# A change to a kernel

A Trainium2 kernel in Tile. Each change is traced through the code before it is run; then its result is given, and at the end why.

## The inputs

From the reference program:

~~~python
D_MODEL = 2048
BATCH = 1
SEQ = 256
DEPTH = 1
HEAD_DIM = 64
N_MIXERS = 4
HEADS_PER_MIXER = 8
GROUP_WIDTH = HEADS_PER_MIXER * HEAD_DIM
MIX_WIDTH = N_MIXERS * GROUP_WIDTH
N_HEADS_TOTAL = N_MIXERS * HEADS_PER_MIXER
SCALE = HEAD_DIM ** -0.5
REL_BUCKETS = 32
REL_MAX_DIST = 2048
DILATED_CONFIGS = ((128, 1), (512, 4), (2048, 16))
SWA_WINDOW = 128
SWA_KV_HEADS = 2
MOBA_BLOCK = 256
MOBA_TOPK = 3
NSA_KV_HEADS = 2
NSA_CMP_BLOCK = 32
NSA_CMP_STRIDE = 16
NSA_CMP_HIDDEN = 128
NSA_SLC_BLOCK = 64
NSA_SLC_TOPN = 16
NSA_WINDOW = 512
BAND_BLOCK = 128
QUERY_CHUNK = 64
N_EXPERTS = 16
N_EXPERT_GROUPS = 4
TOPK_GROUPS = 1
TOPK_EXPERTS = 2
D_EXPERT = 512
NORM_EPS = 1e-6
NEG_INF = -1e30
KV_B = SWA_KV_HEADS * HEAD_DIM
KV_D = NSA_KV_HEADS * HEAD_DIM
IN_COLS = sum(IN_SIZES)
kernel_name = "hybrid_parallel_heads_moe"
_drawn_inputs = setup_inputs
def setup_inputs(seed: int = 0) -> dict:
    key = jax.random.key(seed)
    ks = jax.random.split(key, 24)
    f32 = jnp.float32
    def nrm(k, shape, sc):
        return jax.random.normal(k, shape, f32) * sc
    D, E, F = D_MODEL, N_EXPERTS, D_EXPERT
    cin = NSA_CMP_BLOCK * HEAD_DIM
    return {
        "x": nrm(ks[0], (BATCH, SEQ, D), 1.0),
        "c": nrm(ks[1], (BATCH, D), 1.0),
        "rel_bias": nrm(ks[2], (REL_BUCKETS, N_HEADS_TOTAL), 0.5),
        "router_w": nrm(ks[3], (D, E), D ** -0.5),
        "router_bias": nrm(ks[4], (E,), 0.01),
        "norm1_g": 1.0 + nrm(ks[5], (DEPTH, D), 0.02),
        "norm2_g": 1.0 + nrm(ks[6], (DEPTH, D), 0.02),
        "ada_w": nrm(ks[7], (DEPTH, D, 6 * D), 0.3 * D ** -0.5),
        "ada_b": nrm(ks[8], (DEPTH, 6 * D), 0.02),
        "w_in": nrm(ks[9], (DEPTH, D, IN_COLS), D ** -0.5),
        "nsa_pe_k": nrm(ks[10], (DEPTH, NSA_CMP_BLOCK, HEAD_DIM), 0.5),
        "nsa_pe_v": nrm(ks[11], (DEPTH, NSA_CMP_BLOCK, HEAD_DIM), 0.5),
        "nsa_cmp_w1_k": nrm(ks[12], (DEPTH, cin, NSA_CMP_HIDDEN), cin ** -0.5),
        "nsa_cmp_w2_k": nrm(ks[13], (DEPTH, NSA_CMP_HIDDEN, HEAD_DIM), NSA_CMP_HIDDEN ** -0.5),
        "nsa_cmp_w1_v": nrm(ks[14], (DEPTH, cin, NSA_CMP_HIDDEN), cin ** -0.5),
        "nsa_cmp_w2_v": nrm(ks[15], (DEPTH, NSA_CMP_HIDDEN, HEAD_DIM), NSA_CMP_HIDDEN ** -0.5),
        "sinks": nrm(ks[16], (DEPTH, HEADS_PER_MIXER), 0.5),
        "mix_norm_g": 1.0 + nrm(ks[17], (DEPTH, N_MIXERS, GROUP_WIDTH), 0.02),
        "w_out": nrm(ks[18], (DEPTH, MIX_WIDTH, D), MIX_WIDTH ** -0.5),
        "exp_w_gate": nrm(ks[19], (DEPTH, E, D, F), D ** -0.5),
        "exp_w_up": nrm(ks[20], (DEPTH, E, D, F), D ** -0.5),
        "exp_w_down": nrm(ks[21], (DEPTH, E, F, D), F ** -0.5),
        "final_g": 1.0 + nrm(ks[22], (D,), 0.02),
    }
def setup_inputs(seed=0):
    import zlib
    import numpy as np
    out = dict(_drawn_inputs(seed))
    spreads = {}
    factors = {'norm1_g': 8.0,
     'norm2_g': 5.009,
     'nsa_pe_k': 5.829,
     'nsa_cmp_w2_k': 2.691,
     'sinks': 35.458,
     'mix_norm_g': 8.0,
     'final_g': 8.109}
    for name, (base, spread) in spreads.items():
        noise = np.random.default_rng([zlib.crc32(name.encode()), seed]).standard_normal(out[name].shape)
        drawn = base * np.exp(spread * noise) if base else spread * noise
        out[name] = __import__('jax').numpy.asarray(drawn.astype(out[name].dtype))
    for name, factor in factors.items():
        out[name] = (out[name] * factor).astype(out[name].dtype)
    return out
~~~

## The kernel

This version passes the check below. Parts that the changes do not touch are left out, as marked.

~~~python
import math
from contextlib import ExitStack
import ml_dtypes
import numpy as np
import concourse.bass as bass
import concourse.tile as tile
from concourse import mybir
from concourse._compat import with_exitstack
F32 = mybir.dt.float32
F32R = mybir.dt.float32r
BF = mybir.dt.bfloat16
I32 = mybir.dt.int32
# ... lines 13 to 16 left out
D = 2048
S = 256
KC = D // 128
NE = 16
NP = NE // 2
F = 512
CAP = 64
VEC = {(n, h) for n in ("sc2", "sh2", "g2") for h in range(2)}
TAIL = ("g1",)
# ... lines 26 to 28 left out
MIX = {"A": 0, "B": 1, "C": 2, "D": 3}
UNIT = 1024
TCARGS = {"schedule_with_timeline_sim": True}
NEARLY = 5
SIXTH = 6
ATAG = "ada"
RING = 11
LATE = 3
# ... lines 37 to 45 stand in the diff
HIGH = 0
PACE = {"D": 0, "C": 0.65, "A": 0.5, "B": 0.8}
FRONT = -0.1
AHEAD = 5
W1AT = (1, 3)
COMPAT = (3, 4, 4, 5, 6, 7, 7, 8)
GUORDER = [(c, g) for c in range(6) for g in range(2)] + [(6, 0), (7, 0), (6, 1), (7, 1)]
def shape_constants():
# ... lines 54 to 79 left out
    selm = np.zeros((128, 128), np.float32)
    selm[::32, :] = 1.0
# ... lines 82 to 87 left out
    low = np.broadcast_to(np.tril(np.ones((4, 4), np.float32), -1).reshape(1, 16), (128, 16))
    consts = np.concatenate(
        [ident, upper, selm, sel32, ok.reshape(128, 32), cadd.reshape(128, 32), iota, low], axis=1)
    return {"k_line": line, "k_extra": extra, "k_const": np.ascontiguousarray(consts.astype(np.float32))}
class Stream:
# ... lines 93 to 106 left out
    def pump(self):
        while self.free and self.pos < len(self.units):
            key, load = self.units[self.pos]
            self.pos += 1
            if key is None:
# ... lines 112 to 121 left out
    def done(self, key):
        slot = self.live.pop(key)[1]
        slot[3] -= 1
        if not slot[3] and slot[2]:
            self.free.append(tuple(slot[:3]))
# ... lines 127 to 129 left out
    ctx: ExitStack, tc: tile.TileContext,
    x, ada_w, ada_b, w_in, w1k, w1v, w_out, exp_w_gate, exp_w_up, exp_w_down, final_g,
    pack_rows, pack_rows2, pack_cols, k_line, k_extra, k_const, out,
):
    nc = tc.nc
    V, A, P, G = nc.vector, nc.scalar, nc.tensor, nc.gpsimd
    mm = nc.tensor.matmul
# ... lines 137 to 151 stand in the diff
    gateT = exp_w_gate[0].rearrange("e (c p i) f -> p c e (i f)", p=128, i=2)
    upT = exp_w_up[0].rearrange("e (c p i) f -> p c e (i f)", p=128, i=2)
    downT = exp_w_down[0].rearrange("e (f p) n -> p e f n", p=128)
    def ada_units(col, key, n, kn):
        def mk(u):
            return lambda t: nc.sync.dma_start(
                t.rearrange("p (k n) -> p k n", k=kn), adaT[:, kn * u:kn * u + kn, col:col + n])
# ... lines 159 to 164 left out
    wtiles += [("B", "kb", 0, 2048), ("B", "q", 0, 1536), ("B", "q", 1, 1792)]
# ... lines 166 to 212 left out
    acol = {"sh1": 0, "sc1": 2048, "g1": 4096, "sh2": 6144, "sc2": 8192, "g2": 10240}
# ... lines 214 to 222 left out
    for j in range(8):
# ... lines 224 to 227 left out
        if j % 2:
            units.append(win_units(4)[j // 2])
        elif j:
            units.append(win_units(SIXTH)[j // 2 - 1])
    nw = len(wtiles)
    wkeys = [u[0] for i in range(NEARLY, nw) for u in win_units(i)[3 * (i == SIXTH):]]
    blocks = [k for nm in ("sc2", "g1", "sh2", "g2") if nm not in TAIL for k in ada_blocks(nm)]
# ... lines 235 to 238 left out
    for n, key in enumerate(wkeys):
        order.append(("w",) + key)
# ... lines 241 to 243 left out
        while fi < len(akeys) and fi < (f + FRONT * f * (1 - f)) * len(akeys):
            order.append(("a",) + akeys[fi])
            fi += 1
    order += [("a",) + k for k in akeys[fi:]]
    for it in order:
        if it[0] == "w":
            units.append(win_units(it[1][1])[it[2]])
        elif it[0] == "w1":
            units.append(w1_units(it[1], {"k": w1k, "v": w1v}[it[1]])[it[2]])
        else:
            units.append(ada_block(it[1])[it[2]])
# ... lines 255 to 257 left out
    for i in range(32):
        order2.append(("o",) + opieces[i])
        while fi < len(akeys2) and fi < 1.2 * i + AHEAD:
            order2.append(("a",) + akeys2[fi])
            fi += 1
    order2 += [("a",) + k for k in akeys2[fi:]]
    for it in order2:
        units.append(wout_units(it[1])[it[2]] if it[0] == "o" else ada_block(it[1])[it[2]])
# ... lines 266 to 269 left out
    const = ctx.enter_context(tc.tile_pool(name="const", bufs=1, side="left"))
    psum = ctx.enter_context(tc.tile_pool(name="psum", bufs=1, space=PSUM))
    ring1 = ctx.enter_context(tc.tile_pool(name="ring1", bufs=1, side="left", reuse_waits="tile"))
    tp = ctx.enter_context(tc.tile_pool(name="tp", bufs=1, side="left", reuse_waits="tile"))
    attn_ctx = ctx.enter_context(ExitStack())
    attp = attn_ctx.enter_context(tc.tile_pool(name="attp", bufs=1, side="left", reuse_waits="tile"))
    spl_ctx = ctx.enter_context(ExitStack())
    spl = spl_ctx.enter_context(tc.tile_pool(name="spl", bufs=1, side="right", reuse_waits="tile"))
    h_ctx = ctx.enter_context(ExitStack())
    hp = h_ctx.enter_context(tc.tile_pool(name="hp", bufs=1, side="right", reuse_waits="tile"))
    def ps(tag, shape, name=None, dt=F32):
        return psum.tile(shape, dt, name=name or tag, tag=tag, bufs={"mm": 2, "S": 2, "PT": 2}.get(tag, 1))
# ... lines 282 to 284 left out
    ident = const.tile([128, 128], F32, name="ident")
    nc.sync.dma_start(ident, k_const[:, 0:128])
    kc = const.tile([128, 432], F32, name="kc")
# ... lines 288 to 292 left out
    pkc = const.tile([128, 280], F32, name="pkc")
# ... lines 294 to 300 left out
    upper, selm, sel32 = kc[:, 0:128], kc[:, 128:256], kc[:, 256:288]
# ... lines 302 to 310 left out
    ones = const.tile([128, 128], F32, name="ones")
    V.memset(ones, 1.0)
    def small(shape, name, dt=F32, bufs=2):
        return const.tile(shape, dt, name=name, tag=name, bufs=bufs)
    def rsqrt(dst, v, n, newton=True):
        s = small([128, n], f"rs_s{n}")
# ... lines 317 to 320 left out
        r = small([128, n], f"rs_r{n}")
        V.reciprocal(r, s)
        t = small([128, n], f"rs_t{n}")
# ... lines 324 to 327 left out
    rT = const.tile([128, 128], F32, name="rT")
# ... lines 329 to 331 left out
    cT = const.tile([128, 16], F32, name="cT")
    A.activation(cT, pt[:, 0:16], AF.Silu)
    abT, g1n = rT[:, 16:112], rT[:, 112:128]
    cB = const.tile([128, 16, 32], F32, name="cB")
# ... lines 336 to 338 left out
    gT = const.tile([128, 64], F32, name="gT")
# ... lines 340 to 344 left out
    abP = const.tile([128, 3, 16], F32, name="abP")
# ... lines 346 to 351 left out
    permuted(abP[:, 0, :].unsqueeze(2), abT[:, 48:64].unsqueeze(2), 1, "PT")
    permuted(abP[:, 1, :].unsqueeze(2), abT[:, 64:80].unsqueeze(2), 1, "PT")
    permuted(abP[:, 2, :].unsqueeze(2), g2n.unsqueeze(2), 1, "PT")
    nsink = const.tile([128, 8], F32, name="nsink")
# ... lines 356 to 368 left out
    ssx = const.tile([128, 8], F32, name="ssx")
    vx = const.tile([128, 2], F32, name="vx")
    rx = const.tile([128, 2], F32, name="rx")
    rxb = attp.tile([128, 256], F32, name="rxb", tag="rb", bufs=1)
    xT = attp.tile([128, KC, 256], F32, name="xT", tag="oT")
    def norm1():
# ... lines 375 to 377 left out
                A.activation(junk, x0[t][:, 512 * q:512 * q + 512], AF.Square, accum_out=ssx[:, 4 * t + q:4 * t + q + 1])
        V.tensor_reduce(vx, ssx[:].rearrange("p (t q) -> p t q", t=2), AX.X, OP.add)
        V.tensor_scalar(vx, vx, 1.0 / D, EPS, OP.mult, OP.add)
        rsqrt(rx, vx[:], 2)
        pt = ps("S", [128, 256])
        for t in range(2):
            dg = small([128, 128], "dg", bufs=2)
            V.tensor_scalar(dg, ident, rx[:, t:t + 1], None, OP.mult)
            mm(pt[:, 128 * t:128 * t + 128], ones[:], dg[:], start=True, stop=True)
        V.tensor_copy(rxb, pt)
    def ada_acc(key, us, acc, kn, width):
        if acc is None:
            acc = ps("ada", [128, width])
        bt = Batch()
        for u in us[::-1]:
            w = stream.get((key, u)).rearrange("p (k n) -> p k n", k=kn)
            for kk in range(kn):
                k = kn * u + kk
                j = k % 4
                bt(mm, acc[32 * j:32 * j + 32, :], cB[:, k, :], w[:, kk, :],
                   start=k < 4, stop=k >= KC - 4, tile_position=(0, 32 * j))
        for u in us:
            stream.done((key, u))
        if kn * (us[-1] + 1) < KC:
            return acc
        ev = small([128, 512], "ada_ev", bufs=1)
        A.copy(ev[:, 0:width], acc)
        return ev
    def ada_acc_v(key, u, acc):
        w = stream.get((key, u))
        if acc is None:
            acc = const.tile([128, 1024], F32, name="ada_v", tag="ada_v")
            V.tensor_scalar(acc, w, cT[:, 0:1], None, OP.mult)
        else:
            V.scalar_tensor_tensor(acc, w, cT[:, u:u + 1], acc[:], OP.mult, OP.add)
        stream.done((key, u))
        return acc
    def ada_cols(ev, n, dst, off, gain=None, one=None, tag="PT", bias=None):
        pc = ps(tag, [128, n, 32], name="ada_c")
        if bias is None:
            blocks = ev[:, 0:128 * n].rearrange("p (k j i) -> p j k i", j=4, i=32)
            out_ = lambda j: pc[32 * j:32 * j + 32]
        else:
            blocks = ev[:, 0:128 * n].rearrange("p (c j i two) -> p j c two i", j=4, i=32, two=2)
            out_ = lambda j: pc[32 * j:32 * j + 32].rearrange("p (c two) i -> p c two i", two=2)
        for j in range(4):
            mm(out_(j), selm[:, 0:32] if one is None else one, blocks[:, j],
               start=True, stop=True, tile_position=(0, 32 * j))
        V.transpose(ev[:, 0:32 * n], pc[:].rearrange("p k i -> p (k i)"))
        V.tensor_tensor(dst, ev[:, 0:32 * n].rearrange("p (k i) -> p k i", i=32)[:, :, 0],
                        abT[:, off:off + n] if bias is None else bias, OP.add)
        if gain is not None:
            V.tensor_tensor(dst, dst, gain, OP.mult)
    def spread(cols, dst):
        pr = ps("PT", [128, 4, 128], name="ada_r")
        for i in range(4):
            dg = small([128, 128], "dg", bufs=2)
            V.tensor_scalar(dg, ident, cols[:, i:i + 1], None, OP.mult)
            mm(pr[:, i, :], ones[:], dg[:], start=True, stop=True)
        A.copy(dst, pr[:].rearrange("p i n -> p (i n)"))
    A1 = const.tile([128, KC], F32, name="A1")
    B1 = const.tile([128, KC], F32, name="B1")
    A2 = const.tile([128, KC], F32, name="A2")
    B2 = const.tile([128, KC], F32, name="B2")
    g2c = const.tile([128, KC], F32, name="g2c")
    Hh = hp.tile([128, KC, 256], F32R, name="Hh")
    Hl = hp.tile([128, KC, 256], F32R, name="Hl")
    T = {m: (attp if m == "B" else tp).tile([128, 8, 256], F32, name="T" + m, tag="T" + m) for m in "ABCD"}
    def bias_tiles(i):
        pb = ps("S", [128, 16, 32])
        for u in range(16):
            s0 = 255 - (16 * i + u)
            mm(pb[:, u, :], line[:, s0:s0 + 128], tabs[:], start=True, stop=True)
        for m, n in MIX.items():
            o = T[m][:, :, 16 * i:16 * i + 16].rearrange("p h u -> p u h")
            (A.copy if (i + n) % 2 else V.tensor_copy)(o, pb[:, :, 8 * n:8 * n + 8])
    def three(o, wh, wl, hh, hl, first, last, wstat):
# ... lines 455 to 465 stand in the diff
    def bank(tag):
        b = ps(tag, [128, 2, 256], name="acc")
        mm(b[:].rearrange("p c n -> p (c n)"), zero[:, 0:128], zero[:], start=True, stop=False)
        return b
    def halves(w, tag="whi", tag2="wlo", pool=None):
        bufs = 2 if tag == "v" else SPLITS
        with tc.high_priority(offset=HIGH):
# ... lines 473 to 477 left out
    early = [bank(tag) for tag in ("mm", "mm", "PT", "PT", "S", "pv")]
# ... lines 479 to 511 left out
    for j in range(8):
        ev = None
        for u in range(4):
            ev = ada_acc(("sc1", j), [u], ev, 4, 256)
# ... lines 516 to 521 left out
        ada_cols(ev, 2, A1[:, 2 * j:2 * j + 2], 16 + 2 * j, g1n[:, 2 * j:2 * j + 2], tag=ATAG)
        early_split(2 * j)
        ev = None
        for u in range(4):
            ev = ada_acc(("sh1", j), [u], ev, 4, 256)
        bias_tiles(2 * j + 1)
        ada_cols(ev, 2, B1[:, 2 * j:2 * j + 2], 2 * j, tag=ATAG)
# ... lines 529 to 538 left out
        elif j:
# ... lines 540 to 553 left out
    for i, (m, kind, j, col) in enumerate(wtiles):
        if i < NEARLY:
            continue
        if kind == "g":
            pieces.append((i, 0))
# ... lines 559 to 562 left out
        key = (("w", pieces[n][0]), pieces[n][1])
# ... lines 564 to 567 left out
    evacuated = set()
    def piece_mms(n):
        i, u = pieces[n]
        m, kind, j, col = wtiles[i]
        if kind == "g":
            w = stream.get((("w", i), 0))[:, 0:384].rearrange("p (k n) -> p k n", k=KC)
            o = ps("mm", [128, 256], name="gacc")
# ... lines 575 to 581 left out
            G.memset(gs, 0.0)
            for j in range(4):
                A.copy(gs[32 * j:32 * j + 24], o[32 * j:32 * j + 24, :])
            gp = ps("PT", [128, 2, 24], name="gp")
# ... lines 586 to 593 left out
            acc_banks[i] = ps("mm", [128, 2, 256], name="acc")
        opened = None
        for cc in range(2):
            o = acc_banks[i][:, cc, :]
            for kk in range(4):
                k = 4 * u + kk
                last = k == KC - 1 and cc == 1
                first = k == 0 and cc == 0 and i != SIXTH
                if kind == "v":
                    ts = slice(128 * cc, 128 * cc + 128)
                    ins = three(o, hv[:, kk, :], lv[:, kk, :], Hh[:, k, ts], Hl[:, k, ts], first, last, False)
                else:
                    wh = hv[:, kk, 128 * cc:128 * cc + 128]
                    wl = lv[:, kk, 128 * cc:128 * cc + 128]
                    ins = three(o, wh, wl, Hh[:, k, :], Hl[:, k, :], first, last, True)
                if k == 0:
                    if first:
                        opened = ins
                    elif cc == 1 and opened is not None:
                        behind(ins, opened)
        if u == 3:
            evac(i)
    def transposed_v(vT, dst):
        pv = ps("PT", [128, 2, 128], name="vtr")
        for t in range(2):
            P.transpose(pv[:, t, :], vT[:, 128 * t:128 * t + 128], ident)
        V.tensor_copy(dst, pv[:])
    def evac(i):
        m, kind, j, col = wtiles[i]
        evacuated.add((m, kind, j))
# ... lines 624 to 631 left out
        elif kind == "k":
# ... lines 633 to 636 left out
        elif kind == "v":
# ... lines 638 to 641 left out
        elif kind == "kdc":
            for nm, bb in (("k", b[0]), ("v", b[1])):
                q["c" + nm] = attp.tile([128, 256], F32, name="dc" + nm, tag="dc" + nm)
                (A.copy if nm == "k" else V.tensor_copy)(q["c" + nm], bb)
# ... lines 646 to 658 left out
    def compress():
        q = qkv["D"]
        for nm in "kv":
            blk = attp.tile([128, 16, 2, 16], F32, name="blk", tag="blk", bufs=1)
            G.memset(blk, 0.0)
            z = ps("pv", [128, 2, 128], name="z")
# ... lines 665 to 674 left out
            yield
            part = ps("pv", [128, 128], name="part")
# ... lines 677 to 685 left out
            yield
            hid = ps("pv", [128, 2, 16], name="hid")
# ... lines 688 to 690 left out
            yield
            if nm == "k":
                kp = ps("pv", [128, 2, 15], name="kcp")
# ... lines 694 to 696 left out
                G.memset(q["kc"], 0.0)
                for o in range(2):
                    V.tensor_copy(q["kc"][64 * o:64 * o + 64, :, o, :], kp[64 * o:64 * o + 64])
            else:
                vp = ps("pv", [128, 2, 64], name="vcp")
# ... lines 702 to 706 left out
                G.memset(vc, 0.0)
# ... lines 708 to 710 left out
            yield
    def cmp_probs():
# ... lines 713 to 718 left out
        yield
        pc = attp.tile([128, 2, 8, 32], F32, name="pc", tag="blk", bufs=1)
        G.memset(pc, 0.0)
        pv = pc[:, :, :, 0:15]
        bc = lambda ap: ap[:, :, 0:15].unsqueeze(2).broadcast_to([128, 2, 8, 15])
        for t in range(2):
            for v in range(2):
                V.scalar_tensor_tensor(pv[:, t].rearrange("p (m v) n -> p v m n", v=2)[:, v],
# ... lines 727 to 729 left out
        V.tensor_reduce(st, pv, AX.X, OP.max)
        for t in range(2):
            V.tensor_tensor(pv[:, t], pv[:, t], st[:, t].unsqueeze(2).broadcast_to([128, 8, 15]), OP.subtract)
        yield
        for t in range(2):
            A.activation(pv[:, t], pv[:, t], AF.Exp)
            V.tensor_tensor(pv[:, t], pv[:, t], cok[:, t:t + 1, 0:15].broadcast_to([128, 8, 15]), OP.mult)
        V.tensor_reduce(st, pv, AX.X, OP.add)
# ... lines 738 to 740 left out
        for t in range(2):
            V.tensor_tensor(pv[:, t], pv[:, t], st[:, t].unsqueeze(2).broadcast_to([128, 8, 15]), OP.mult)
        yield
        pcT = attp.tile([128, 2, 256], F32, name="pcT")
        pp = ps("pv", [128, 2, 256], name="pcTp")
# ... lines 746 to 751 left out
        yield
    def attention(m):
# ... lines 754 to 756 left out
        if m == "D":
            yield from comp
            yield from cmp_probs()
# ... lines 760 to 773 left out
        def scores(n, bt):
            t, var = items[n]
            sps = [ps("S", [128, 384], name="sp") for _ in range(2)]
            qh = [q["q"][64 * v:64 * v + 64, t, :] for v in range(2)]
            kh = [ktile(t, var, v) for v in range(2)]
            for v in (1, 0):
                bt(mm, sps[v][:, 0:128], qh[v][:, 0:128], kh[v][:, 0:128], start=True, stop=True)
            for v in (1, 0):
                bt(mm, sps[v][:, 128:384], qh[v][:, 128:256], kh[v], start=True, stop=True)
            den2 = small([128, 2, 2], "den", bufs=4)
            es2 = small([128, 2, 2], "es", bufs=4) if m == "B" else None
            probs[n] = (den2, es2)
            for v in range(2):
                sp, h = sps[v], head(t, v)
                Th = T[m][:, h, :]
                pr = attp.tile([128, 384], F32, name="prob", tag="prob", bufs=4)
                mx = small([128, 2], "mx", bufs=4)
                V.tensor_tensor_reduce(out=pr[:, 0:128], in0=sp[:, 0:128], in1=Th[:, 128:256], scale=1.0, scalar=3e38,
                                       op0=OP.add, op1=OP.min, accum_out=mx[:, 0:1])
                V.tensor_tensor_reduce(out=pr[:, 128:384], in0=sp[:, 128:384], in1=Th, scale=1.0, scalar=3e38,
                                       op0=OP.add, op1=OP.min, accum_out=mx[:, 1:2])
                if m == "B":
                    V.tensor_scalar(mx, mx, nsink[:, h:h + 1], None, OP.min)
                den = den2[:, v]
                A.activation(pr[:, 0:128], pr[:, 0:128], AF.Exp, bias=mx[:, 0:1], scale=-1.0, accum_out=den[:, 0:1])
                A.activation(pr[:, 128:384], pr[:, 128:384], AF.Exp, bias=mx[:, 1:2], scale=-1.0, accum_out=den[:, 1:2])
                if m == "B":
                    A.activation(es2[:, v], mx, AF.Exp, bias=sink[:, h:h + 1])
                probs[n, v] = pr
        def normalise(n):
            t, var = items[n]
            den, es = probs.pop(n)
            if es is not None:
                V.tensor_tensor(den, den[:], es[:], OP.add)
            V.reciprocal(den, den[:])
            if m == "D":
                gate = q["g"][:, :, 2 * t:2 * t + 2, var].rearrange("p t v -> p v t")
                V.tensor_tensor(den, den[:], gate, OP.mult)
            for v in range(2):
                pr = probs[n, v]
                A.mul(pr[:, 0:128], pr[:, 0:128], den[:, v, 0:1])
                A.mul(pr[:, 128:384], pr[:, 128:384], den[:, v, 1:2])
        def transp(n, bt):
            for v in range(2):
                pr = probs.pop((n, v))
                pp = ps("PT", [128, 384])
                for b in range(3):
                    bt(P.transpose, pp[:, 128 * b:128 * b + 128], pr[:, 128 * b:128 * b + 128], ident)
                sb = attp.tile([128, 384], F32, name="probT", tag="probT", bufs=4)
                A.copy(sb, pp[:])
                PTs[n, v] = sb
        def values(n, bt):
            t, var = items[n]
            first = var in (0, 1)
            last = var in (0, 2)
            if first:
                opv[t] = ps("pv", [128, 256], name="opv")
            o = opv[t]
            oh = [o[64 * v:64 * v + 64, :] for v in range(2)]
            pT = [PTs.pop((n, v)) for v in range(2)]
            for v in range(2):
                if m == "D" and first:
                    h = head(t, v)
                    bt(mm, oh[v], q["vc"][:, h // 4, h % 4, :], q["pcT"][:, h // 4, :], start=True, stop=False)
            for v in (1, 0):
                bt(mm, oh[v], vtile(t, var, v, 0), pT[v][:, 0:256], start=first and m != "D", stop=False)
            for v in (1, 0):
                bt(mm, oh[v][:, 128:256], vtile(t, var, v, 1), pT[v][:, 256:384], start=False, stop=last)
            if last:
                o = opv.pop(t)
                s = attp.tile([128, 256], F32, name="sq", tag="sq", bufs=2)
                A.activation(s, o[:], AF.Square)
                A.copy(oT[:, 4 * mi + t, :], o[:])
                sq[t] = s
        ssum = attp.tile([128, 256], F32, name="ssum", tag="dck", bufs=1)
        def sums(t):
            if t == 1:
                V.tensor_tensor(ssum, sq[0][:], sq[1][:], OP.add)
# ... lines 852 to 858 stand in the diff
            bt = Batch()
            if n >= 2:
                values(n - 2, bt)
                if items[n - 2][1] in (0, 2):
# ... lines 863 to 869 stand in the diff
                normalise(n)
            yield
        pb = ps("pv", [128, 2], name="ssqp")
        for t in range(2):
            mm(pb[:, t:t + 1], ssum[:, 128 * t:128 * t + 128], ones[:, 0:1], start=True, stop=True)
# ... lines 875 to 880 stand in the diff
            V.tensor_scalar(dg, ident, rb[:, t:t + 1], None, OP.mult)
            mm(rr[:, 128 * t:128 * t + 128], ones[:], dg[:], start=True, stop=True)
        for t in range(4):
            ci = 4 * mi + t
            V.scalar_tensor_tensor(oT[:, ci, :], oT[:, ci, :], gmix[:, ci:ci + 1], rr[:], OP.mult, OP.mult)
        yield
    def run(gen):
        for _ in gen:
            pass
    side = []
    credit = [0.0]
    def step(r):
        credit[0] += r
        while credit[0] >= 1:
            credit[0] -= 1
            while side:
                got = next(side[0], "end")
                if got == "wait":
                    credit[0] = 0
                    return
                if got != "end":
                    break
                side.pop(0)
    acc_of = {}
    def ada_finish(key, ev):
        nm, b, width = key
        n = width // 128
        d = slice(4 * b, 4 * b + n)
        if nm == "g1":
            pr = ps("PT", [128, 512], name="g1p")
            mm(pr[:], selm, ev[:], start=True, stop=False)
            mm(pr[:], ident[0:8, 4 + b:5 + b].broadcast_to([8, 128]), fa8[:], start=False, stop=True)
            A.copy(g1b[:, b % 2], pr[:])
            return
        one = ones[:, 0:32] if width == 1024 else None
        if nm == "g2":
            ada_cols(ev, n, g2c[:, d], 80 + 4 * b, one=one)
        else:
            dst, bias = (A2, abP[:, 1, d]) if nm == "sc2" else (B2, abP[:, 0, d])
            ada_cols(ev, n, dst[:, d], 0, abP[:, 2, d] if nm == "sc2" else None, one=one, bias=bias)
    late_cols = []
    def ada_item(key, u):
        if key[2] == 1024:
            r = ada_acc_v(key, u, acc_of.get(key))
        elif u % 2 == 0:
# ... lines 926 to 929 left out
        if u == KC * key[2] // UNIT - 1:
            ev = acc_of.pop(key)
            late_cols.append([0, lambda: ada_finish(key, ev)])
    def finish_cols(age):
        for c in late_cols:
            c[0] += 1
        while late_cols and late_cols[0][0] > age:
            late_cols.pop(0)[1]()
# ... lines 938 to 941 left out
    for it in order:
        if it[0] == "w":
# ... lines 944 to 948 left out
            finish_cols(DELAY)
            piece_mms(pn)
            pn += 1
            for _ in range(COMPAT.count(pn)):
                next(comp, None)
            step(PACE[m])
            if u == 3 and wtiles[i][1:3] == ("q", 0) or pn == 1:
                side.append(attention(m))
        elif it[0] == "a":
            ada_item(it[1], it[2])
    finish_cols(0)
    h_ctx.close()
    op_ctx = ctx.enter_context(ExitStack())
    ohl = op_ctx.enter_context(tc.tile_pool(name="ohl", bufs=1, side="right", reuse_waits="tile"))
# ... lines 963 to 969 left out
    while len(side) > 1:
        step(1)
    osp = {}
    def wsplit(ii):
        key = (("o", opieces[ii][0]), opieces[ii][1])
# ... lines 975 to 981 left out
    ss1 = const.tile([128, 2, 5], F32, name="ss1")
    late = wrA = bsb = rt = xt = g1b = fa8 = selb = None
    def attention_done():
        nonlocal late, wrA, bsb, rt, xt, g1b, fa8, selb
        while side:
            step(1)
        osplit("B")
        attn_ctx.close()
        late = ctx.enter_context(tc.tile_pool(name="late", bufs=1, side="left", reuse_waits="tile"))
        xt = late.tile([128, 2, D], F32, name="xt")
        g1b = late.tile([128, 2, 512], F32, name="g1b", tag="y1")
        stream.add_slots(late, [f"s{i}" for i in range(LATE)])
        fa8 = late.tile([8, 512], F32, name="fa8")
        G.dma_start(fa8[0:4], final_g.rearrange("(q n) -> q n", q=4))
        G.dma_start(fa8[4:8], pack_rows[48:64, :].rearrange("(q r) n -> q (r n)", q=4))
        wrA = late.tile([128, KC, 32], F32, name="wrA", tag="sg")
        G.memset(wrA, 0.0)
        wrP = late.tile([128, KC, NE], F32, name="wrP", tag="he")
        permuted(wrP[:], wr, NE, "pv")
        V.tensor_tensor(wrA[:, :, 0:16], wrP[:], A2[:].unsqueeze(2).broadcast_to([128, KC, 16]), OP.mult)
        wb = late.tile([128, KC, 16], F32, name="wb", tag="y2")
# ... lines 1003 to 1019 stand in the diff
        for t in range(2):
            xs = xt[:, t, c0:c0 + w]
            V.tensor_tensor(tms[:, t, 0:w], banks[n, h.start][t], g1b[:, n % 2, h], OP.mult)
            V.tensor_tensor(xs, xs, tms[:, t, 0:w], OP.add)
        for t in range(2):
            i = n + h.start // 256
            A.activation(tms[:, t, 0:w], xt[:, t, c0:c0 + w], AF.Square, accum_out=ss1[:, t, i:i + 1])
    def router_part(n):
        x1T = late.tile([128, 4, 256], F32, name="x1T", tag="y2")
        for kk in range(0, 4, 2):
            px = ps("PT", [128, 2, 256])
            for i in range(2):
                k = 4 * n + kk + i
                for t in range(2):
                    P.transpose(px[:, i, 128 * t:128 * t + 128],
                                xt[:, t, 256 * (k // 2) + i:256 * (k // 2) + 256:2], ident)
# ... lines 1036 to 1041 left out
    def logits(c):
        if c == 6:
            rts = late.tile([128, 256], F32, name="rts", tag="heT")
            A.copy(rts, rt[:])
            for t in range(2):
                ins = mm(lg[:, t, :], rts[:, 128 * t:128 * t + 128], sel32[:, 0:16], start=t == 0, stop=False).ins
                if t == 0:
                    opened = ins
                else:
                    behind(ins, opened)
        x1T = late.tile([128, 4, 256], F32, name="x1T", tag="y2")
        px = ps("PT", [128, 2, 256])
        for t in range(2):
            for i in range(2):
                P.transpose(px[:, i, 128 * t:128 * t + 128], xt[:, t, 256 * c + i:256 * c + 256:2], ident)
        for i in range(2):
            (A.copy if i else V.tensor_copy)(x1T[:, i, :], px[:, i, :])
        for i in range(2):
            for t in range(2):
# ... lines 1061 to 1066 stand in the diff
            ada_item(it[1], it[2])
            continue
# ... lines 1069 to 1075 stand in the diff
            xload(XLOAD.index(i))
        if stream.pos >= nbefore and not once:
            once.append(1)
            stream.add_slots(late, ONCE, 0)
        for ii in range(i, min(i + SPLITS, len(opieces))):
            wsplit(ii)
        hi, lo = osp.pop(i)
        if n < 3:
# ... lines 1084 to 1092 left out
        else:
            h, q = divmod(u, 4)
            if q == 0:
                banks[n, 256 * h] = [ps("mm" if h else "S", [128, 512], name="oacc")[:, 0:256] for _ in range(2)]
            hi, lo = [a.rearrange("p (k n) -> p k n", k=4) for a in (hi, lo)]
            for t in range(2):
                ts = slice(128 * t, 128 * t + 128)
                for kk in range(4):
# ... lines 1101 to 1107 stand in the diff
            router_part(RPART.index((n, u)))
        if n == 3 and u % 4 == 3:
            add_part(3, slice(256 * (u // 4), 256 * (u // 4) + 256))
# ... lines 1111 to 1116 stand in the diff
    stream.add_slots(late, ["y0", "y1", "y2"])
    v1 = const.tile([128, 2], F32, name="v1")
    V.tensor_reduce(v1, ss1[:], AX.X, OP.add)
    V.tensor_scalar(v1, v1, 1.0 / D, EPS, OP.mult, OP.add)
    rs1 = const.tile([128, 2], F32, name="rs1")
    root = rsqrt(rs1, v1[:], 2)
    A.activation(small([128, 1], "warm"), root[:, 0:1], AF.Sigmoid)
    z3 = [128, 2, 16]
    def rt_(name, shape=z3):
        return late.tile(shape, F32, name=name)
    logit = rt_("logit")
    for t in range(2):
        V.scalar_tensor_tensor(logit[:, t], lg[:, t], rs1[:, t:t + 1], bsb[:], OP.mult, OP.add)
    aff = rt_("aff")
    known = A.activation(aff, logit, AF.Sigmoid).ins
# ... lines 1132 to 1143 left out
    ahead = late.tile([128, 10, 4, 8], F32, name="ahead", tag="heT")
# ... lines 1145 to 1151 left out
    sel = late.tile(z3, BF, name="sel")
# ... lines 1153 to 1159 left out
    comb2 = const.tile([128, 2, 16], F32, name="comb2")
# ... lines 1161 to 1165 left out
    posm = const.tile([128, 2, 16], F32, name="posm")
    V.scalar_tensor_tensor(posm, rk[:, 0:2], 1.0, sel[:], OP.add, OP.mult)
    def y(t, cs):
        return xt[:, t, cs]
# ... lines 1170 to 1173 left out
    def xview(t, c):
        return xt[:, t, 256 * c:256 * c + 256].rearrange("p (m i) -> p i m", i=2)
# ... lines 1176 to 1186 left out
    def slots(q):
        oh4[q] = late.tile([128, 2, 4, CAP], F32R, name="oh4", tag="oh4", bufs=2)
        for t in range(2):
            ins = V.tensor_tensor(oh4[q][:, t], iota.unsqueeze(1).broadcast_to([128, 4, CAP]),
                            posm[:, t, 4 * q:4 * q + 4].unsqueeze(2).broadcast_to([128, 4, CAP]), OP.is_equal)
        return ins.ins
    def weights(p):
# ... lines 1194 to 1197 left out
        M = late.tile([128, 256], F32R, name="M", tag="M", bufs=2)
# ... lines 1199 to 1202 left out
        wsl = late.tile([128, 1], F32, name="wsl", tag="wsl", bufs=2)
# ... lines 1204 to 1207 left out
    def gather(q):
        xg = xgs[q] = ep.tile([128, KC, 4 * CAP], F32, name="xg", tag="xg", bufs=1)
        for c in range(KC // 2):
            if q == 0 and 2 <= c + 1 < KC // 2:
                xsplit(c + 1, ins)
            pg = ps("pv" if c % 2 else "ada", [128, 2, 4 * CAP], name="pg")
# ... lines 1214 to 1217 left out
            for i in range(2):
# ... lines 1219 to 1221 left out
                else:
                    ins = V.tensor_scalar(xg[:, k, :], pg[:, i, :], A2[:, k:k + 1], B2[:, k:k + 1], OP.mult, OP.add).ins
            yield
# ... lines 1225 to 1227 left out
    first = gather(0)
    next(first)
    ssy = const.tile([128, 2, 7], F32, name="ssy")
    fgr, g2r = [], []
    for p in range(NP):
        xg = xgs[p // 2]
        gp = ps("mm", [128, 512], name="gatep")
        up = ps("mm", [128, 512], name="upp")
        for n, (c, g) in enumerate(GUORDER):
            if p == 0 and c < 6 and g == 0 or p == 0 and c == 6:
                next(first, None)
            if (c, g) == (6, 0):
                weights(p)
            if p == 0 and n in (6, 8, 10, 12):
                b = n // 2 - 3
                if b % 2 == 0:
                    g2r.append(late.tile([128, 1024], F32, name="g2r", tag=ONCE[3 + b // 2]))
# ... lines 1245 to 1247 left out
            bt = Batch()
            for i in range(2):
                k = 2 * c + i
                if not p:
                    bt = Batch()
                for e in (1, 0):
                    w = stream.get(keys[e])[:, 512 * i:512 * i + 512]
                    s0 = 2 * CAP * (p % 2) + CAP * e
                    bt(mm, o[64 * e:64 * e + 64, :], xg[:, k, s0:s0 + CAP], w, start=k == 0, stop=k == KC - 1)
            for key in keys:
                stream.done(key)
        run(first)
        if p == 0:
            yo2 = late.tile([128, 2, 512], F32, name="yo", tag="yo")
        sg = late.tile([128, F], F32, name="sg", tag="sg", bufs=1)
        A.activation(sg, gp[:], AF.Silu)
        he = late.tile([128, F], F32, name="he", tag="he", bufs=1)
# ... lines 1265 to 1270 left out
        if p == NP - 1:
            for h in range(2):
                fgr.append(stream.spare(f"fgr{h}"))
                for b in range(2):
                    pf = ps("pv", [128, 512], name="pf")
# ... lines 1276 to 1279 left out
        heT = late.tile([128, 4, 128], F32, name="heT", tag="heT", bufs=1)
# ... lines 1281 to 1284 left out
        def scatter(i, cs, yh, yl):
            w = cs.stop - cs.start
            for t in range(2):
                o = ps("PT" if w == 512 else "S", [128, 512], name="sco")[:, 0:w]
                ts = slice(128 * t, 128 * t + 128)
                M = st[p]["M"][:, ts]
                if yl is None:
# ... lines 1292 to 1296 left out
                if p == NP - 1:
                    on_v = w < 512 and t
                    jk = late.tile([128, 512], F32, name="jk2", tag="he" if on_v else "sg", bufs=1)
# ... lines 1300 to 1304 left out
                    if i + t == 0:
                        A.activation(small([128, 1], "warm"), ssy[:, 0, 0:1], AF.Sqrt)
        last = p == NP - 1
        downs = [(slice(512 * n, 512 * n + 512), n) for n in range(4 - last)]
        if last:
            downs += [(slice(1536 + 128 * c, 1664 + 128 * c), 3) for c in range(4)]
        pend = None
        for i, (cs, n) in enumerate(downs):
            w = cs.stop - cs.start
            dn = ps("S" if w == 512 else "mm", [128, 512], name="dn")[:, 0:w]
            for f in range(4):
                if not last or n < 2:
# ... lines 1317 to 1319 left out
                elif n == 2:
# ... lines 1321 to 1327 left out
                bt = Batch()
                for e in (1, 0):
                    bt(mm, dn[64 * e:64 * e + 64, :], heT[:, f, 64 * e:64 * e + 64], ws[e], start=f == 0, stop=f == 3)
# ... lines 1331 to 1339 left out
            else:
                yhl = late.tile([128, 2, 512], F32R, name="yhl", tag="yhl", bufs=2)
# ... lines 1342 to 1347 left out
    def final_norm(parts):
        vy = small([128, 2], "vy")
        V.tensor_reduce(vy, ssy[:, :, 0:parts], AX.X, OP.add)
        V.tensor_scalar(vy, vy, 1.0 / D, EPS, OP.mult, OP.add)
        ry = small([128, 2], "ry")
# ... lines 1353 to 1363 left out
    most = const.tile([128, 1], F32, name="most")
    V.tensor_reduce(most, tot[:], AX.X, OP.max)
    full = const.tile([128, 1], I32, name="full")
# ... lines 1367 to 1374 left out
    with tc.If(some > 0):
        rinv = late.tile([128, 2], F32, name="rinv", tag="wsl", bufs=2)
        V.reciprocal(rinv, rs1[:])
        for t in range(2):
            for n in range(4):
                for c in (2 * n, 2 * n + 1):
                    V.tensor_tensor(xview(t, c), xpart(xh, t, c).bitcast(F32), xpart(xl, t, c).bitcast(F32), OP.add)
                V.tensor_scalar(xt[:, t, 512 * n:512 * n + 512], xt[:, t, 512 * n:512 * n + 512], rinv[:, t:t + 1],
                                None, OP.mult)
        with tc.For_i(0, NE, 1) as e:
            one = bass.ds(e, 1)
            for t in range(2):
                col = small([128, 1], "wcol")
                V.tensor_copy(col, comb2[:, t, one])
                hT = ep.tile([128, KC, 128], F32, name="hTo", tag="xg", bufs=1)
                for k0 in range(0, KC, 4):
                    pg = ps("pv", [128, 4, 128], name="pgo")
                    for i in range(4):
                        for x_ in (xh, xl):
                            mm(pg[:, i, :], x_[:, t, i % 2, 64 * (k0 + i - i % 2):64 * (k0 + i - i % 2) + 128].bitcast(F32), ident,
                               start=x_ is xh, stop=x_ is xl)
# ... lines 1396 to 1398 left out
                acc = [ps("mm", [128, 512], name="acco") for _ in range(2)]
                for k in range(KC):
                    for w_, o in ((exp_w_gate, acc[0]), (exp_w_up, acc[1])):
                        rows_ = w_[0, one, 256 * (k // 2):256 * (k // 2) + 256, :].rearrange("e (p i) f -> e p i f", i=2)
                        w = wo(o is acc[1], rows_[:, :, k % 2])
                        mm(o[:], hT[:, k, :], w, start=k == 0, stop=k == KC - 1)
                sg = late.tile([128, F], F32, name="sgo", tag="sg", bufs=1)
                A.activation(sg, acc[0][:], AF.Silu)
                he = late.tile([128, F], F32, name="heo", tag="he", bufs=1)
# ... lines 1408 to 1411 left out
                heT = late.tile([128, 4, 128], F32, name="heTo", tag="heT", bufs=1)
# ... lines 1413 to 1429 left out
def arrays_of(inputs):
# ... lines 1431 to 1437 left out
    got["pack_cols"] = np.ascontiguousarray(np.concatenate(
        [np.asarray(inputs["nsa_cmp_w2_k"])[0], np.asarray(inputs["nsa_cmp_w2_v"])[0], tab3,
         np.broadcast_to(np.asarray(inputs["sinks"])[0], (128, 8)),
         np.broadcast_to(np.asarray(inputs["router_bias"]), (128, NE)), wr], axis=1))
    got.update(shape_constants())
    return got
def kernel(**inputs):
# ... lines 1445 to 1448 left out
    for name, a in arrays_of(inputs).items():
        arrays[f"in_{name}_dram"] = a
        args.append(nc.dram_tensor(f"in_{name}_dram", a.shape, mybir.dt.from_np(a.dtype), kind="ExternalInput").ap())
    args.append(nc.dram_tensor("out_0_dram", (1, S, D), F32, kind="ExternalOutput").ap())
# ... lines 1453 to 1456 left out
~~~

## The check

Each version is built for the chip and then run in the instruction-level simulator with its race detector on. The run must end, and the outputs must be finite and agree with the reference within bounds. A version can fail by a data race, a semaphore race, a deadlock, NaN or inf, wrong values, a read of memory that it has not written, or a refusal by the build. The simulator fills memory that was never written with NaN and refuses most reads of bytes that still belong to an earlier tile. Tile gives a tile its slot at its first write; tiles of one tag take their slots in the order in which the code first writes them, while other ready work may be reordered; a deadlock over slots is found when the kernel is built.

## Change 1, to the kernel above

~~~diff
--- before.py
+++ after.py
@@ -37,9 +37,9 @@
 EXTRA = 0
 WORDER = ((0, range(6)), (1, range(6)), (0, (6, 7)), (1, (6, 7)), (2, range(8)), (3, range(8)))
 RPART = ((1, 7), (2, 1), (3, 1))
-ADONE = 4
-BSTEP = 3
-XLOAD = (6, 8, 15, 22)
+ADONE = 12
+BIAS = 18
+XLOAD = (12, 13, 15, 22)
 ONCE = ("yhl", "yhl", "yo", "ga", "gb")
 DELAY = 1
 SPLITS = 2
@@ -137,15 +137,23 @@
     def behind(ins, other):
         tc.add_manual_dep(ins, other.name, mybir.DependencyInfo(
             mybir.DependencyClass.NoSync, mybir.DependencyReason.DATA), reason="order")
+    chain = [None, False]
+    def chained(ins, first=False):
+        if chain[1]:
+            if first and chain[0] is not None:
+                behind(ins, chain[0])
+            chain[0] = ins
     class Batch:
         prev = None
         def __call__(self, op, *args, **kw):
             if self.prev is None:
                 ins = op(*args, **kw).ins
+                chained(ins, True)
             else:
                 with tc.high_priority():
                     ins = op(*args, **kw).ins
                 behind(ins, self.prev)
+                chained(ins)
             self.prev = ins
     adaT = ada_w[0].rearrange("(k p) n -> p k n", p=128)
     winT = w_in[0].rearrange("(k p) n -> p k n", p=128)
@@ -455,11 +463,13 @@
         if wstat:
             ins = mm(o, wl, hh, start=first, stop=False)
             mm(o, wh, hl, start=False, stop=False)
-            mm(o, wh, hh, start=False, stop=last)
+            end = mm(o, wh, hh, start=False, stop=last)
         else:
             ins = mm(o, hh, wl, start=first, stop=False)
             mm(o, hl, wh, start=False, stop=False)
-            mm(o, hh, wh, start=False, stop=last)
+            end = mm(o, hh, wh, start=False, stop=last)
+        chained(ins.ins, True)
+        chained(end.ins)
         return ins.ins
     zero = attp.tile([128, 512], BF, name="zero")
     G.memset(zero, 0.0)
@@ -852,7 +862,22 @@
             elif t > 1:
                 V.tensor_tensor(ssum, ssum[:], sq[t][:], OP.add)
         N = len(items)
-        for n in range(N + 2):
+        if m == "B":
+            while (m, "q", 1) not in evacuated:
+                yield "wait"
+            for b in range(2 * N + 2):
+                bt = Batch()
+                if b % 2 == 0:
+                    if b:
+                        transp(b // 2 - 1, bt)
+                    if b < 2 * N:
+                        scores(b // 2, bt)
+                        normalise(b // 2)
+                elif b > 1:
+                    values(b // 2 - 1, bt)
+                    sums(b // 2 - 1)
+                yield
+        for n in range(0 if m == "B" else N + 2):
             if n < N:
                 while (m, "q", items[n][0] // 2) not in evacuated:
                     yield "wait"
@@ -863,7 +888,7 @@
                     sums(items[n - 2][0])
             if 1 <= n <= N:
                 transp(n - 1, bt)
-                if n == N and m != "B":
+                if n == N:
                     stream.add_slots(tp, ["T" + m], 2)
             if n < N:
                 scores(n, bt)
@@ -875,6 +900,8 @@
         rb = small([128, 2], "rb")
         V.tensor_scalar(rb, pb[:], 1.0 / 512, EPS, OP.mult, OP.add)
         rsqrt(rb, rb[:], 2, newton=False)
+        if m == "B":
+            yield
         rr = ps("pv", [128, 256], name="rr")
         for t in range(2):
             dg = small([128, 128], "dg", bufs=2)
@@ -1003,17 +1030,20 @@
         V.tensor_tensor(wb, wrP[:], B2[:].unsqueeze(2).broadcast_to([128, KC, 16]), OP.mult)
         wbs = late.tile([128, 16], F32, name="wbs")
         V.tensor_reduce(wbs, wb[:].rearrange("p k e -> p e k"), AX.X, OP.add)
-        bb = ps("pv", [128, 16], name="bb")
-        mm(bb[:], ones[:], wbs[:], start=True, stop=True)
-        bsb = late.tile([128, 16], F32, name="bsb")
-        V.tensor_copy(bsb, bb[:])
         selb = late.tile([128, 2, 128], BF, name="selb")
         V.tensor_copy(selb[:, 0], upper)
         V.tensor_copy(selb[:, 1], ones[:])
         rt = ps("pv", [128, 256], name="rt")
+        return wbs
+    def router_bias(wbs):
+        bb = ps("PT", [128, 16], name="bb")
+        mm(bb[:], ones[:], wbs[:], start=True, stop=True)
+        b = late.tile([128, 16], F32, name="bsb")
+        V.tensor_copy(b, bb[:])
+        return b
     def xload(n):
         for t in range(2):
-            nc.sync.dma_start(xt[:, t, 512 * n:512 * n + 512], x[0, 128 * t:128 * t + 128, 512 * n:512 * n + 512])
+            (G if n < 2 else nc.sync).dma_start(xt[:, t, 512 * n:512 * n + 512], x[0, 128 * t:128 * t + 128, 512 * n:512 * n + 512])
     def add_part(n, h):
         tms = late.tile([128, 2, 512], F32, name="tm", tag="y0")
         c0, w = 512 * n + h.start, h.stop - h.start
@@ -1061,6 +1091,8 @@
                 mm(lg[:, t, :], x1T[:, i, 128 * t:128 * t + 128], wrA[:, 2 * c + i, 0:16], start=False,
                    stop=c == 7 and i == 1 and t == 1)
     banks, once, lg = {}, [], None
+    chain[1] = True
+    next(side[0], None)
     i = -1
     for it in order2:
         if it[0] == "a":
@@ -1069,7 +1101,9 @@
         i += 1
         n, u = it[1:]
         if i == ADONE:
-            attention_done()
+            wbs = attention_done()
+        if i == BIAS:
+            bsb = router_bias(wbs)
         if i > ADONE:
             finish_cols(DELAY)
         if i in XLOAD:
@@ -1101,7 +1135,8 @@
                     ci = 4 * MIX["DCAB"[q]] + kk
                     three(banks[n, 256 * h][t], hi[:, kk, :], lo[:, kk, :], Oh[:, ci, ts], Ol[:, ci, ts],
                           q == 0 and kk == 0, q == 3 and kk == 3, False)
-        step(BSTEP)
+        if i < ADONE:
+            next(side[0], None)
         if n < 3 and u == 7:
             add_part(n, slice(0, 512))
         if (n, u) in RPART:
@@ -1111,6 +1146,7 @@
             if u == 3:
                 lg = ps("S", [128, 2, 16], name="lg")
             logits(6 + u // 4)
+    chain[1] = False
     op_ctx.close()
     spl_ctx.close()
     ep = ctx.enter_context(tc.tile_pool(name="ep", bufs=1, side="right", reuse_waits="tile"))
~~~

### Trace

1. The diff in order, without judgement.
   - Constants: `ADONE` 4 to 12, `BSTEP` removed, `BIAS = 18` added, `XLOAD` becomes (12, 13, 15, 22).
   - `chain`/`chained`: NoSync edges on PE between the groups issued by `Batch` and by `three`.
   - `attention("B")`: a loop of 2N+2 half-steps over PSUM tags S, PT, pv. Its `add_slots` guard is dropped, and a `yield` is added before `rr`.
   - `attention_done` returns `wbs`. `router_bias` builds `bb` on tag PT and `bsb` in `late`.
   - `xload` 0 and 1 move to the GpSimd queue.
   - order2 loop: chain switched on, one `next(side[0], None)` before it and one per piece while `i < ADONE`; `attention_done` at 12, the bias at 18; chain off at the end.

2. Piece numbers. `WORDER` gives (0, u=0..5) at i=0..5, (1, u=0..5) at i=6..11, (0,6) at 12, (0,7) at 13, (1,6) at 14, (1,7) at 15. The q order is "DCAB", and the new `ADONE` of 12 fits the first B pieces being u=6. Lines 255 to 257 and 1084 to 1092 are left out, but `XLOAD` fits as well: column block 0 is loaded at 12 and added at 13.

3. Do the banks of n=1 collide with attention B? The tags of the n<3 banks stand in left-out lines. B with four items runs scores at b=0, 2, 4, 6. With the prime at b=0, i=0 runs b=1 and i=5 runs b=6, so every S tile of B is requested before piece 6. PT is used last at b=8 (i=7), and values at b=9 (i=8). The tail runs at i=9 to 11 on pv. If B was already advanced by `while len(side) > 1: step(1)`, everything moves earlier. No conflict follows from printed lines.

4. Can `side[0]` be missing or exhausted? The `while len(side) > 1` loop leaves one generator. `next(..., None)` tolerates exhaustion without popping, and `step(1)` in `attention_done` pops it. For B, `add_slots` under `n == N` sits in a loop over `range(0)`, so it never runs for B. That equals the old guard.

5. Order inside the B loop. At b even, `transp(b//2-1)` reads `probs[n, v]`, set by `scores` two half-steps before and scaled by `normalise`. At b=3, `values(0)` pops `PTs[0, v]`, which `transp(0)` wrote at b=2; the last is b=9 with `values(3)`. `sums(0)` to `sums(3)` follow their values. `ssum` is first written at t=1, from `sq[0]` and `sq[1]`; `sq` has 2 bufs, and t=2 comes after that add. Closed.

6. GpSimd `xload` writes `xt` in SBUF from `x` in F32 with no cast, so the queue is legal. `xt` is created at i=12 before `xload(0)` at i=12, and `add_part(0)` reads columns 0..511 at i=13. Tile supplies the semaphore wait.

7. `router_bias(wbs)` writes `bsb` at i=18. The first printed reader is `logit`, after the loop. The outer `bsb` is assigned in the same function scope, and the remaining `nonlocal` does no harm. `bb` on PT is evacuated by `V.tensor_copy`. Closed.

8. The gate g1 is next. `add_part` reads `g1b[:, n % 2, h]`. The only printed writer is `A.copy(g1b[:, b % 2], pr[:])` in `ada_finish`, run from `late_cols` by `finish_cols`. The writer needs `g1b` to be a tile, and it is `None` until `attention_done`, which is why the order2 loop guards the call with `if i > ADONE`.

9. When do the g1 blocks arrive? `ada_finish` for g1 multiplies a 512-wide `ev`, so a block has KC*512/1024 = 8 units. Units are issued while `fi < 1.2 * i + AHEAD` with AHEAD = 5. Unit 7 needs 1.2i+5 > 7, hence i=2; unit 15 needs > 15, hence i=9; unit 23 needs i=16. So at i=12 `late_cols` holds block 0 and block 1, each with age 0. `finish_cols(0)` before order2 emptied anything older.

10. Does block 0 finish before `add_part(0)`? At i=12, `i > ADONE` is 12 > 12, false, and `attention_done` itself calls no `finish_cols`. At i=13 `finish_cols(DELAY)` runs with DELAY = 1: both ages go 0 to 1, and the test `late_cols[0][0] > age` is 1 > 1, false. Nothing is popped. After the matmuls of (0,7), still at i=13, `if n < 3 and u == 7: add_part(n, slice(0, 512))` emits `V.tensor_tensor(tms..., banks..., g1b[:, 0, h], OP.mult)`. The writers for b=0 and b=1 are emitted only at i=14, where the age becomes 2.

11. Could another line have written `g1b[:, 0]`? It is created in `attention_done` as `late.tile([128, 2, 512], ..., tag="y1")`, and the writes there after it go to the stream's slots, a PSUM tile, `fa8`, `wrA`, `wrP`, `wb`, `wbs` and `selb`. None writes `g1b`. With the old ADONE of 4, i=5 made age 1 and i=6 ran block 0, seven pieces before i=13. The new value removes that margin. Dependency tracking cannot repair it, since a later write in program order becomes a write after the read.

12. A second strain on the same delay: `ev = small([128, 512], "ada_ev", bufs=1)`. Block 0's `ev` is read by the g1p matmul emitted at i=14, while block 1's `ev` is first written at i=9. That copy must wait for the matmul. Is it a cycle? The block 2 batch at i=11 waits for the single "ada" bank, hence for that copy, and the chain puts the pieces from i=12 behind it. The g1p matmul is a plain `mm` outside the chain. It needs `fa8`, a PT bank and `ev` of block 0, and `fa8` needs only attention B finished. B's chained batches are emitted by i=8, ahead of the block 2 batch. So the matmul can be moved forward and the copy proceeds. The printed lines show no closed cycle, though a scheduler less free to reorder would find one here.

13. Chained edges in general: each `first=True` points to an instruction emitted earlier on PE, so the edges run forward in code. `chained(end.ins)` names the last of three matmuls, and matmuls run in program order by the Trainium skill's TensorE page. No added cycle is seen.

14. Weighing: the read of `g1b[:, 0]` at i=13 precedes every write to that tile in program order, on every schedule. Its bytes are unwritten, or still belong to attention tiles that lay on the left side before `late`. The `ada_ev` wait is only a possible stall. The forecast is a refused or unwritten read at `add_part(0)`, with a build-time complaint or a slot deadlock as less likely forms.

Verdict before the run: it reads memory that it has not written, or goes out of bounds (chance of passing: 5 in 100).

### Result

The version read memory that it had not written, or went out of bounds.

~~~text
RuntimeError: Attempt to read data for sbuf tensor g1b_5579 (id: 763) accessed memory that's potentially conflicting with
  - sq_5378 (line 854, id: 729)
  - sq_5444 (line 854, id: 739)
~~~

## Trying a fix

Step 10 found this fault. The message names `g1b` over the bytes of `sq` (line 854), an attention tile. The repair must emit block 0's `ada_finish` after `attention_done` and before `add_part(0)`, so the ageing call must also run at piece 12.

~~~diff
--- before.py
+++ after.py
@@ -1105,5 +1105,5 @@
         if i == BIAS:
             bsb = router_bias(wbs)
-        if i > ADONE:
+        if i >= ADONE:
             finish_cols(DELAY)
         if i in XLOAD:
~~~

At piece 12 `attention_done` creates `g1b` and `fa8`, and both ages become 1. At piece 13 they become 2, so both halves of `g1b` are written before `add_part(0)`. Block 2 completes only at piece 16 and cannot overwrite half 0 early. The `ada_ev` wait keeps its shape with its matmul emitted sooner. The remaining risk is a later fault that the stopped run hid, or a slot wait through left-out lines. Chance of passing: 82 in 100.

The patched version passed the check.

The run confirms that the patched version passes the whole check; it was not run on a chip. The patch cures the fault: by the printed count both copies into `g1b` are now emitted at i=13, ahead of `add_part(0)`. No hunk of the change is given up. The count of blocks, block 2 at piece 16 included, rests on the left-out contents of `akeys2`. No other printed place needs the same mend.

## Why change 1 failed

Program order decides this: a dependency tracker keeps a write that comes later in the code behind an earlier read of the same bytes. With `ADONE = 4` the same lines were safe, since block 0 was written at i=6.

A chip would be harmed too: by the code, columns 0 to 511 of the residual would be gated with leftover attention data (not run).

The trace in hindsight. Steps 10 and 11 decided it, and their counts hold.

Step 3 is false in "The tail runs at i=9 to 11 on pv": with its own prime at b=0, `ssqp` is at i=9 and `rr` at i=10; i=11 only ends the generator. That prime holds only if B had not started. When `step` pops an ended generator it goes on to the next one in the same call, so if `while len(side) > 1: step(1)` pops the last one ahead of B, B has run b=0 before the prime and each of these numbers is at least one earlier.

Steps 2, 3 and 9 lean on left-out lines: the piece order, the items of B, the contents of `akeys2`.

Step 12's doubt about `ada_ev` is not what the message reports; no slot deadlock was reported. The patched version keeps the single `ada_ev` buffer and passed, so that wait closes no cycle there.

To carry over. When a change moves the point after which queued work may be emitted, replay the queue's ages iteration by iteration up to the first reader, and check that the writer is emitted before it in program order.
